# A change to a kernel

A Trainium2 kernel in Tile. Each change is traced through the code before it is run; then its result is given, and at the end why.

## The inputs

From the reference program:

~~~python
D_MODEL = 1024
BATCH = 1
SEQ = 1024
DEPTH = 1
N_MEM = 256
EPS = 1e-6
HEAD_DIM = 64
DIL_PATTERNS = ((128, 1), (512, 4), (2048, 16))
N_GROUPS = len(DIL_PATTERNS)
ATTN_SLOTS = 4
ATTN_HEADS = N_GROUPS * ATTN_SLOTS
ATTN_WIDTH = ATTN_HEADS * HEAD_DIM
ATTN_OUT = ATTN_SLOTS * HEAD_DIM
ROT_DIM = HEAD_DIM // 4
ROPE_THETA = 500000.0
CONV_WIDTH = 768
CONV_K = 3
MEM_HEADS = 4
MEM_HEAD_DIM = 128
MEM_WIDTH = MEM_HEADS * MEM_HEAD_DIM
N_BRANCH = 3
IN_SIZES = (ATTN_WIDTH, ATTN_WIDTH, ATTN_WIDTH, CONV_WIDTH, CONV_WIDTH, CONV_WIDTH,
            MEM_WIDTH, N_BRANCH * D_MODEL)
IN_COLS = sum(IN_SIZES)
IN_SPLITS = tuple(int(c) for c in np.cumsum(IN_SIZES)[:-1])
N_EXPERT_GROUPS = 4
EXPERTS_PER_GROUP = 8
N_EXPERTS = N_EXPERT_GROUPS * EXPERTS_PER_GROUP
TOP_K = 2
EXPERT_FF = 512
MOE_BLOCK = 256
kernel_name = 'hybrid_dilated_conv_mem_hmoe_block'
~~~

The reference program's inputs, by name, type and shape:

~~~text
x: float32 [1, 1024, 1024]
mem: float32 [1, 256, 1024]
positions: int32 [1, 1024]
g_mix: float32 [1, 1024]
g_mem: float32 [1, 1024]
w_in: float32 [1, 1024, 8192]
g_qn_attn: float32 [1, 64]
g_kn_attn: float32 [1, 64]
w_conv: float32 [1, 3, 768]
w_mem_kv: float32 [1, 1024, 1024]
g_qn_mem: float32 [1, 128]
g_kn_mem: float32 [1, 128]
w_proj_attn: float32 [1, 256, 1024]
w_proj_conv: float32 [1, 768, 1024]
w_proj_mem: float32 [1, 512, 1024]
w_out: float32 [1, 1024, 1024]
g_ffn: float32 [1, 1024]
w_router_group: float32 [1, 1024, 4]
b_router_group: float32 [1, 4]
w_router_expert: float32 [1, 1024, 32]
b_router_expert: float32 [1, 32]
w_gate: float32 [1, 32, 1024, 512]
w_up: float32 [1, 32, 1024, 512]
w_down: float32 [1, 32, 512, 1024]
~~~

## The kernel

This version passes the check below. Parts that the changes do not touch are left out, as marked.

~~~python
import math
from fractions import Fraction
from contextlib import ExitStack
import numpy as np
import concourse.bass as bass
import concourse.tile as tile
from concourse import mybir
from concourse.masks import make_identity
from concourse._compat import with_exitstack
F32 = mybir.dt.float32
F32R = mybir.dt.float32r
BF = mybir.dt.bfloat16
I32 = mybir.dt.int32
U32 = mybir.dt.uint32
AF = mybir.ActivationFunctionType
OP = mybir.AluOpType
# ... lines 17 to 19 left out
P = 128
S = 1024
D = 1024
NT = S // P
KT = D // P
# ... lines 25 to 32 left out
NE = 32
# ... lines 34 to 39 left out
class WStream:
    def __init__(self, nc, raw, hl, raw_bufs, hl_bufs):
# ... lines 42 to 44 left out
        self.n_raw = self.n_split = self.n_done = 0
    def add(self, shape, loads):
        self.specs.append((shape, loads))
        return len(self.specs) - 1
    def _load(self):
        i = self.n_raw
# ... lines 51 to 59 left out
        self.n_raw += 1
    def _split(self):
        i = self.n_split
        while self.n_raw <= i:
            self._load()
        r = self.raws.pop(i)
        n = r.shape[1]
        t = self.hl.tile([P, 2, 512], F32R, name="whl", tag="whl")
        self.nc.scalar.activation(t[:, 0, :n], r, AF.Copy)
        self.nc.vector.tensor_tensor(t[:, 1, :n], r, t[:, 0, :n].bitcast(F32), OP.subtract)
        self.parts[i] = t
        self.n_split += 1
        while self.n_raw < min(len(self.specs), self.n_split + self.raw_bufs):
            self._load()
    def start(self):
        while self.n_raw < min(len(self.specs), self.raw_bufs):
            self._load()
    def get(self, i):
        while self.n_split <= i:
            assert self.n_split < self.n_done + self.hl_bufs
            self._split()
        return self.parts[i]
    def done(self, i, k=1):
        assert i == self.n_done
        self.n_done += 1
        self.parts.pop(i)
        self.pump(k)
    def pump(self, k=1):
        while k > 0 and self.n_split < min(len(self.specs), self.n_done + self.hl_bufs):
            self._split()
            k -= 1
# ... lines 91 to 98 stand in the diff
        while True:
            for k, (t, _, fn) in enumerate(self.q):
                if all_ or t <= self.t:
                    self.q.pop(k)
                    fn()
# ... lines 104 to 118 stand in the diff
                      w_conv, w_mem_kv, g_qn_mem, g_kn_mem, w_proj_attn, w_proj_conv,
                      w_proj_mem, w_out, g_ffn, w_rg, b_rg, w_re, b_re, w_gate, w_up, w_down,
                      out):
    nc = tc.nc
    ctx.enter_context(tc.manual_schedule())
# ... lines 124 to 131 left out
    bigA = ctx.enter_context(tc.tile_pool(name="bigA", bufs=4))
    bigB = ctx.enter_context(tc.tile_pool(name="bigB", bufs=4))
    r8 = ctx.enter_context(tc.tile_pool(name="r8", bufs=6))
    m8 = ctx.enter_context(tc.tile_pool(name="m8", bufs=2))
    mm = ctx.enter_context(tc.tile_pool(name="mm", bufs=4, space=PSUM))
    tr = ctx.enter_context(tc.tile_pool(name="tr", bufs=2, space=PSUM))
    sm = ctx.enter_context(tc.tile_pool(name="sm", bufs=2, space=PSUM))
# ... lines 139 to 145 stand in the diff
        return bigA.tile([P, 2, 1024], dt, name=name, tag="a8")
    def b8(name, dt=F32):
        return bigB.tile([P, 2, 1024], dt, name=name, tag="b8")
    def bank(name="mmb"):
        return mm.tile([P, 512], F32, name=name, tag="mm")
# ... lines 151 to 154 left out
    def st(shape, name, dt=F32, bufs=None):
        return small.tile(shape, dt, name=name, tag=name, **({"bufs": bufs} if bufs else {}))
    def bc_rows(ap, n):
        return bass.AP(tensor=ap.tensor, offset=ap.offset, ap=[[0, P], [1, n]])
    def rsqrt(ss, n, inv_d):
        a = st([P, n], f"rq_a{n}")
        nc.vector.tensor_scalar(a, ss, inv_d, EPS, op0=OP.mult, op1=OP.add)
        y = st([P, n], f"rq_y{n}")
        nc.vector.tensor_scalar(y.bitcast(I32), a.bitcast(I32), -0.5, float(0x5F3759DF),
                                op0=OP.mult, op1=OP.add)
        t = st([P, n], f"rq_t{n}")
# ... lines 166 to 170 left out
    def rsqrt_pool(ss, n, inv_d):
        a, y, t = (st([P, n], f"rp_{c}{n}", bufs=1) for c in "ayt")
        nc.gpsimd.tensor_scalar(a, ss, inv_d, EPS, op0=OP.mult, op1=OP.add)
        nc.gpsimd.tensor_scalar(y.bitcast(I32), a.bitcast(I32), -0.5, float(0x5F3759DF),
# ... lines 175 to 183 left out
        nc.tensor.matmul(ps, lhsT=lh, rhs=rh, start=first, stop=False)
        nc.tensor.matmul(ps, lhsT=lh, rhs=rl, start=False, stop=False)
        nc.tensor.matmul(ps, lhsT=ll, rhs=rh, start=False, stop=last)
    def split(hi, lo, src, g=None):
        if g is None:
            nc.scalar.activation(hi, src, AF.Copy)
            nc.vector.tensor_tensor(lo, src, hi.bitcast(F32), OP.subtract)
        else:
            nc.scalar.activation(hi, src, AF.Copy, scale=g)
            nc.vector.scalar_tensor_tensor(lo, src, g, hi.bitcast(F32), op0=OP.mult, op1=OP.subtract)
# ... lines 194 to 252 left out
    hT = [r8.tile([P, 2, S], F32R, name=f"hT{k}", tag="r8") for k in range(6)]
# ... lines 254 to 275 left out
    at = ExitStack()
    atc = at.enter_context(tc.tile_pool(name="atc", bufs=1))
# ... lines 278 to 302 left out
    def rope_tables():
# ... lines 304 to 309 left out
        for j in range(8):
            nc.gpsimd.tensor_scalar(ang[:, :, j], pf, float(inv[j]), None, op0=OP.mult)
        two_pi = Fraction(62831853071795864769252867665590057683943387987502, 10 ** 49)
        MAGIC = 1.5 * 2.0 ** 23
        def parts(unit, bits, n):
            c, rem = [], unit
            for _ in range(n):
                q = Fraction(2) ** (math.floor(math.log2(float(rem))) - bits + 1)
                v = int(rem / q) * q
                c.append(float(v))
# ... lines 320 to 326 left out
        def turns(n, a, unit):
            nc.gpsimd.tensor_scalar(n, a, float(1 / unit), MAGIC, op0=OP.mult, op1=OP.add)
# ... lines 329 to 348 left out
        def sines():
            nc.vector.tensor_scalar(tt, ang, -1.0, None, op0=OP.mult)
            nc.vector.tensor_tensor(tt, ang, tt, OP.max)
            hp = float(np.float32(math.pi / 2))
            nc.vector.tensor_scalar(tt, tt, -1.0, hp, op0=OP.mult, op1=OP.add)
            nc.vector.tensor_scalar(tt, tt, float(math.pi / 2 - hp), None, op0=OP.add)
# ... lines 355 to 358 left out
    jp = atc.tile([P, 256], F32, name="jp")
    maskI = atc.tile([P, 256], F32, name="maskI")
    maskE = atc.tile([P, 128], F32, name="maskE")
    mask3 = atc.tile([P, 128], F32, name="mask3")
# ... lines 363 to 369 stand in the diff
    nc.gpsimd.dma_start(gqk[:, 1], bc_rows(g_kn_attn, HD))
    def att_consts():
        nc.gpsimd.iota(jp, pattern=[[1, 256]], base=0, channel_multiplier=-1,
                       allow_small_or_imprecise_dtypes=True)
# ... lines 374 to 377 left out
        nc.gpsimd.iota(par, pattern=[[1, 128]], base=128, channel_multiplier=-1)
        nc.vector.tensor_scalar(par, par, 1, None, op0=OP.bitwise_and)
        nc.vector.tensor_scalar(mask3, par, 0.0, None, op0=OP.is_equal)
        for m_ in (maskI, maskE, mask3):
            nc.vector.tensor_scalar(m_, m_, -1.0, -NEG, op0=OP.add, op1=OP.mult)
# ... lines 383 to 393 stand in the diff
        sq = smb("sq")
        nc.scalar.activation(sq, ps, AF.Square)
        ss = st([P, 8], "ss8")
        nc.vector.tensor_reduce(ss, sq.rearrange("p (h d) -> p h d", d=HD), AX.X, OP.add)
        y = rsqrt(ss, 8, 1.0 / HD)
        qn = atp.tile([P, 8, HD], F32, name="qn", tag="qn", bufs=3)
        nc.vector.tensor_tensor(qn, ps.rearrange("p (h d) -> p h d", d=HD),
                                y[:, :, None].to_broadcast([P, 8, HD]), OP.mult)
        qv = qn.rearrange("p (s h) d -> p s h d", s=2)
        nc.gpsimd.tensor_tensor(qv, qv, gqk[:, :, None, :].to_broadcast([P, 2, 4, HD]), OP.mult)
# ... lines 404 to 406 left out
        for o_, c in ((rA, 0), (rB, 1)):
            for s in range(2):
                nc.gpsimd.tensor_tensor(o_[:, :, s], rot[:, :, s],
                                        cs[:, c, t][:, None, :].to_broadcast([P, 8, 8]), OP.mult)
        nc.gpsimd.tensor_tensor(rot[:, :, 0], rA[:, :, 0], rB[:, :, 1], OP.subtract)
        nc.gpsimd.tensor_tensor(rot[:, :, 1], rA[:, :, 1], rB[:, :, 0], OP.add)
        def tp():
            if t == 0:
                qT[g], kT[g] = a8("qT"), a8("kT")
# ... lines 416 to 420 left out
            L = S // dil
            for c, dst in ((0, qT[g]), (1, kT[g])):
                for pr in range(2):
# ... lines 424 to 426 left out
                    if c == 0:
                        nc.scalar.activation(d, src, AF.Copy)
# ... lines 429 to 431 left out
        E.later(4 if t == 0 else lag.get(t, 3), tp)
    def qk_units(g):
        def unit(t):
            def u():
# ... lines 436 to 440 left out
                ps = bank()
                for kt in range(KT):
                    w = ws.get(W["qk", g][kt])
                    mm3(ps, hcols(kt, slice(t * P, (t + 1) * P)), (w[:, 0], w[:, 1]),
# ... lines 445 to 550 left out
    def softmax_unit(ps, nh, nk, mask, qt, h0, g):
        pt = atp.tile([P, 512], F32, name="pt", tag="pt", bufs=4)
        sg = statg[g]
        for h in range(nh):
            c = slice(h * nk, (h + 1) * nk)
            nc.vector.tensor_tensor_reduce(out=pt[:, c], in0=ps[h], in1=mask, scale=1.0,
                                           scalar=-3e38, op0=OP.add, op1=OP.max,
                                           accum_out=sg[:, qt, 0, h0 + h:h0 + h + 1])
        nb = st([P, 4], "nb")
        nc.vector.tensor_scalar(nb[:, :nh], sg[:, qt, 0, h0:h0 + nh], -0.125, None, op0=OP.mult)
        for h in range(nh):
            c = slice(h * nk, (h + 1) * nk)
            nc.scalar.activation(pt[:, c], pt[:, c], AF.Exp, bias=nb[:, h:h + 1], scale=0.125,
                                 accum_out=sg[:, qt, 1, h0 + h:h0 + h + 1])
        return pt
    def pT_of(pt):
# ... lines 567 to 570 left out
        nc.scalar.activation(r, p, AF.Copy)
        return r
    def att_units(g):
        dil = DILS[g]
        L = S // dil
# ... lines 576 to 578 left out
        og[g] = b8(f"og{g}")
        ov = og[g].rearrange("p a (i r) -> p a r i", r=dil)
        sel = lambda T_, h: T_[(h % 2) * 64:(h % 2 + 1) * 64, h // 2]
        def four():
            b_ = [bank(), bank()]
            return [b_[h % 2][:, (h // 2) * P:(h // 2 + 1) * P] for h in range(4)]
        def interior(r, i0, kt0, qt, pr):
            t0_ = r * L + i0
            def u():
                ps = [bank()[:, :256] for _ in range(2)]
# ... lines 589 to 594 left out
                def pv():
                    r_ = pT_of(pt)
                    def fin():
                        po = smb("po")
                        for h in range(2):
                            for kb in range(2):
                                c = (2 * h + kb) * P
                                nc.tensor.matmul(
                                    po[h * 64:(h + 1) * 64, :P],
                                    lhsT=v[:, kt0 + kb, (2 * pr + h) * 64:(2 * pr + h + 1) * 64],
# ... lines 605 to 611 stand in the diff
            base = r * L
            def u():
                ps = four()
                for h in range(4):
                    for s, (i0, kt_) in enumerate(((L - 64, kt_hi), (0, kt_lo))):
                        nc.tensor.matmul(ps[h][s * 64:(s + 1) * 64],
                                         lhsT=sel(q, h)[:, base + i0:base + i0 + 64],
# ... lines 619 to 621 left out
                def pv():
                    r_ = pT_of(pt)
                    def fin():
# ... lines 625 to 630 left out
                                    lhsT=v[:, kt_, h * 64:(h + 1) * 64],
                                    rhs=r_[:, h * P + s * 64:h * P + s * 64 + 64],
                                    start=True, stop=True)
                        pv_ = po[:, :256].rearrange("p (a c) -> p a c", a=2)
# ... lines 635 to 641 stand in the diff
            def u():
                ps = four()
                for h in range(4):
                    nc.tensor.matmul(ps[h],
# ... lines 646 to 648 left out
                def pv():
                    r_ = pT_of(pt)
                    def fin():
                        po = smb("po")
                        for h in range(4):
                            nc.tensor.matmul(
                                po[(h % 2) * 64:(h % 2 + 1) * 64, (h // 2) * P:(h // 2 + 1) * P],
                                lhsT=v[:, T, h * 64:(h + 1) * 64], rhs=r_[:, h * P:(h + 1) * P],
                                start=True, stop=True)
# ... lines 658 to 664 stand in the diff
            for s in range(7):
                for pr in range(2):
                    interior(0, 64 + 128 * s, s, s, pr)
            edge(0, 7, 0, 7)
# ... lines 669 to 692 left out
    def att_group(g, before, fillers, at):
        statg[g] = st([P, NT, 2, 4], "statg", bufs=2)
        for u in qk_units(g):
            E.unit(u)
        for u in before:
            E.unit(u)
        units = att_units(g)
        for i, u in enumerate(units):
            while at and at[0] == i:
                E.unit(fillers.pop(0))
                at.pop(0)
            E.unit(u)
        for u in fillers:
            E.unit(u)
        E.later(4, lambda: put_stats(g))
# ... lines 708 to 723 left out
        nc.scalar.activation(ee, ee, AF.Exp, scale=0.125)
# ... lines 725 to 730 left out
    def combine(ftp, ee, sel, oT1):
        fT = ftp.tile([12, S], F32, name="fT")
        for hf in range(2):
# ... lines 734 to 737 left out
            nc.scalar.activation(fT[:, hf * 512:(hf + 1) * 512], p[:12], AF.Copy)
        for pr in range(2):
            oT[pr] = b8("oT0", F32R) if pr == 0 else oT1
            for hf in range(2):
                def u(pr=pr, hf=hf):
                    o = slice(hf * 512, (hf + 1) * 512)
                    for g in range(3):
                        ps = bank()
# ... lines 746 to 751 left out
                    split(oT[pr][:, 0, o], oT[pr][:, 1, o], og[0][:, pr, o])
                E.later(1 + 2 * pr + hf, u)
    merged = []
    def gate_steps(chunks, jj, o, last, cuts=()):
        pg = bank()
# ... lines 757 to 767 left out
    def proj_mm(chunks, nk, zT, jj, o, last):
        pp = bank()
# ... lines 770 to 777 left out
    halves = [(jj, hf, slice(hf * 512, (hf + 1) * 512), jj == 1 and hf == 1)
              for jj in range(2) for hf in range(2)]
    def gate0(cb, jj, hf, o, last, raw=False, cuts=()):
# ... lines 781 to 784 left out
        def end():
            pg = next(g)
            if len(merged) <= cb:
                E.flush()
                merged.append(a8("merged"))
# ... lines 790 to 796 stand in the diff
        return [step] * len(cuts) + [end]
    def proj0(cb, jj, hf, o, last):
        def u():
            pp = proj_mm([W["proj0"][cb]], 2, oT, jj, o, last)
            m_ = merged[cb][:, jj, o]
            nc.vector.tensor_tensor(m_, pp, m_, OP.mult)
            ws.pump()
        E.unit(u)
    def project(b, nk, zT, tp_, mid=None, gates={}):
        for cb in range(4):
            gch, pch = W["proj", b][cb]
            for jj, hf, o, last in halves:
                def u(jj=jj, hf=hf, o=o, last=last, cb=cb, gch=gch, pch=pch):
                    pg = gates.pop((cb, jj, hf), None) or gate_mm(gch, jj, o, last)
                    sg = tp_.tile([P, 512], F32, name="sg", tag="sg")
                    nc.scalar.activation(sg, pg, AF.Sigmoid)
# ... lines 813 to 815 left out
                    m_ = merged[cb][:, jj, o]
                    nc.vector.tensor_tensor(sg, pp, sg, OP.mult)
                    nc.gpsimd.tensor_tensor(m_, m_, sg, OP.add)
                    ws.pump()
                E.unit(u)
# ... lines 821 to 832 left out
    att_group(1, v2[:4], v2[4:] + [mem_kv(k_, m_) for k_ in ("mk", "mv") for m_ in range(2)],
# ... lines 834 to 837 left out
    for u in sum(g0[4:6], []):
        E.unit(u)
    at.close()
    with tc.tile_pool(name="oT1p", bufs=1) as o1p:
        oT1 = o1p.tile([P, 2, S], F32R, name="oT1")
        with tc.tile_pool(name="ftp", bufs=1) as ftp:
            ee, sel = group_weights(ftp)
            for u in sum(g0[6:10], []):
                E.unit(u)
# ... lines 847 to 853 stand in the diff
        zT = [b8(f"zT{j}", F32R) for j in range(4)]
        zT += [zp.tile([P, 2, S], F32R, name=f"zT{j}", tag=f"zT{j}") for j in range(4, 6)]
        with tc.tile_pool(name="cvp", bufs=1) as cv:
            up = cv.tile([P, S + 2], F32, name="up")
            nc.vector.memset(up[:, 0:1], 0.0)
            nc.vector.memset(up[:, S + 1:S + 2], 0.0)
            for j in range(6):
                cxs = {}
                def cpart(s, hf, j=j):
                    ps = bank()
                    o = slice(hf * 512, (hf + 1) * 512)
# ... lines 865 to 871 left out
                    if s == 0:
                        cxs[hf] = cv.tile([P, 512], F32, name="cx", tag="cx", bufs=2)
                        nc.scalar.activation(cxs[hf], ps, AF.Copy)
# ... lines 875 to 877 left out
                    else:
                        y = cv.tile([P, 512], F32, name="yc", tag="cx", bufs=2)
                        nc.scalar.activation(y, up[:, hf * 512:hf * 512 + 512], AF.Copy,
                                             scale=wc[:, j, 0:1])
# ... lines 882 to 886 left out
                        split(zT[j][:, 0, o], zT[j][:, 1, o], y)
                    ws.pump(2)
                for s in (0, 2, 1):
                    for hf in range(2):
                        E.unit(lambda s=s, hf=hf: cpart(s, hf))
        with tc.tile_pool(name="pjc", bufs=2) as pj:
# ... lines 893 to 897 left out
    kvs = mp.tile([P, 2 * D], F32, name="kvs")
    nc.gpsimd.dma_start(kvs, kv_d)
    kmT = kvs[:, 0:D].rearrange("p (h m) -> p h m", h=4)
    vm = kvs[:, D:2 * D].rearrange("p (k c) -> p k c", k=2)
# ... lines 902 to 908 left out
        ps = bank()
# ... lines 910 to 926 left out
    def mem_s(t, qm):
# ... lines 928 to 938 left out
        def softmax():
            dns = []
            for hp in range(2):
                pt = mpt.tile([P, 512], F32, name="mpP", tag="mpP", bufs=4)
                dn = st([P, 2], "mdn")
                for h in range(2):
                    c = slice(h * 256, (h + 1) * 256)
                    nc.scalar.activation(pt[:, c], sps[hp][:, c], AF.Exp, bias=nbs[hp][:, h:h + 1],
                                         scale=msc, accum_out=dn[:, h:h + 1])
# ... lines 948 to 982 left out
    for t in range(NT + 3):
        def u(t=t):
# ... lines 985 to 988 left out
            if carry:
                mem_pv(*carry.pop())
# ... lines 991 to 993 left out
            soft = mem_s(a, qm) if qm is not None else None
# ... lines 995 to 1000 left out
            if b >= 0:
                mem_pv(b, 0, r_)
                carry.append((b, 1, mem_pT(b, 1)))
# ... lines 1004 to 1008 left out
        E.unit(u)
    mem_pv(*carry.pop())
    mps.close()
    def msplit(t):
        m_ = m8.tile([P, 2, KT, P], F32R, name="mt", tag="m8")
        for cb in range(4):
            c = slice(2 * cb, 2 * cb + 2)
            split(m_[:, 0, c], m_[:, 1, c], merged[cb][:, :, t * P:(t + 1) * P])
        return m_
# ... lines 1018 to 1020 left out
    post = ctx.enter_context(tc.tile_pool(name="post", bufs=1, side="right"))
    iob = post.tile([P, P], BF, name="iob")
    iot = post.tile([P, NE], F32, name="iot")
    tri = post.tile([P, P], BF, name="tri")
    ones = post.tile([P, P], BF, name="ones")
    pcol = post.tile([P, 1], F32, name="pcol")
    aux = post.tile([P, NT, 9], BF, name="aux")
    base = post.tile([P, 9], BF, name="base")
    prio = post.tile([P, 4], F32, name="prio")
    xe = [post.tile([P, D], F32, name=f"xe{i}") for i in range(2)]
    wts = post.tile([P, 2, NT], F32, name="wts")
    pos = post.tile([P, NT, NE], F32, name="pos")
# ... lines 1033 to 1039 stand in the diff
    br = post.tile([P, 36], F32, name="br")
    wr = op_.tile([P, KT, 36], F32, name="wr")
    gfT = op_.tile([P, KT], F32, name="gfT")
    gffn = op_.tile([P, D], F32, name="gffn")
    def router_loads():
# ... lines 1045 to 1049 left out
        nc.gpsimd.dma_start(gffn, bc_rows(g_ffn, D))
    def router_consts():
        nc.gpsimd.tensor_tensor(wr, wr, gfT[:, :, None].to_broadcast([P, KT, 36]), OP.mult)
        nc.gpsimd.memset(ones, 1.0)
        nc.gpsimd.memset(base, 0.0)
        nc.gpsimd.memset(base[:, 1:2], 0.5)
        for t_ in xe:
            nc.gpsimd.memset(t_, 0.0)
        nc.gpsimd.iota(jq[:, 0], pattern=[[1, P]], base=0, channel_multiplier=-1,
                       allow_small_or_imprecise_dtypes=True)
        nc.gpsimd.iota(jq[:, 1], pattern=[[1, P]], base=1, channel_multiplier=0,
                       allow_small_or_imprecise_dtypes=True)
        nc.gpsimd.tensor_copy(iob, jq[:, 1])
        nc.gpsimd.tensor_scalar(iot, jq[:, 1, :NE], -1.0, None, op0=OP.add)
        nc.gpsimd.tensor_scalar(tri, jq[:, 0], 0.0, None, op0=OP.is_ge)
        nc.gpsimd.tensor_scalar(pcol, jq[:, 0, 0:1], -1.0, None, op0=OP.mult)
        nc.gpsimd.tensor_copy(aux[:, :, 0], pcol.to_broadcast([P, NT]))
        nc.gpsimd.tensor_scalar(aux[:, :, 1], iot[:, :NT], -64.0, None, op0=OP.add)
        nc.gpsimd.tensor_scalar(prio, iot[:, 0:4], -1.0, 4.0, op0=OP.mult, op1=OP.add)
    E.later(4, router_loads)
    E.later(6, router_consts)
    project(2, 4, omT, pj, first_split, mgates)
    pjs.close()
    gu_v = [w.rearrange("e (p a) f -> e p (a f)", a=8) for w in (w_gate, w_up)]
    dn_v = w_down.rearrange("e (p a) d -> e p (a d)", a=4)
    class XStream:
# ... lines 1076 to 1082 stand in the diff
            if kind == "dn":
                return i
            self.chunks += [(i, 0), (i, 1)]
# ... lines 1086 to 1092 stand in the diff
            self.n_raw += 1
        def ahead(self):
            while self.n_raw < min(len(self.specs), self.n_rel + self.n_ahead):
                self.load()
        def piece(self, i):
            while self.n_raw <= i:
                self.load()
            return self.raws[i]
        def release(self, i):
            self.raws.pop(i)
            self.n_rel += 1
            self.ahead()
        def split(self, eng=None):
            r, h = self.chunks[self.n_split]
            src = self.piece(r)[:, h]
            t = c8.tile([P, 2, 1024], F32R, name="xhl", tag="xhl")
            nc.scalar.activation(t[:, 0], src, AF.Copy)
            (eng or nc.vector).tensor_tensor(t[:, 1], src, t[:, 0].bitcast(F32), OP.subtract)
            self.parts[self.n_split] = t
            self.n_split += 1
            if h == 1:
                self.release(r)
        def get(self, i):
            while self.n_split <= i:
                self.split()
            return self.parts[i]
        def done(self, i):
            assert i == self.n_done
            self.n_done += 1
            self.parts.pop(i)
            for _ in range(2):
# ... lines 1124 to 1130 stand in the diff
                              for i in range(2)], [])
    def plan_dn(e):
        XW["d", e] = [xs_.add("dn", dn_v[e][:, i * 2048:(i + 1) * 2048]) for i in range(2)]
    for e in range(NE):
        plan_gu(0, e)
# ... lines 1136 to 1141 left out
    plan_dn(NE - 1)
    class Routing:
        def __init__(self, pool):
            T = lambda name, sh, dt=F32: pool.tile(sh, dt, name=name)
# ... lines 1146 to 1149 left out
            self.M = T("Mh", [P, 2, NT, NE], BF)
            self.gmx = T("gmx", [P, NT])
            self.oh = T("oh", [P, NT, 4])
            self.em = None
        def top2(self, a, b):
            n = b - a
            b4, b48 = [P, n, 4], [P, n, 4, 8]
            l_, oh, em, gmx = lg[:, a:b], self.oh[:, a:b], self.em[:, a:b], self.gmx[:, a:b]
            bl = [P, n, 36]
            nc.vector.tensor_tensor(l_, l_, rsx[:, a:b, None].to_broadcast(bl), OP.mult)
            nc.vector.tensor_tensor(l_, l_, br[:, None, :].to_broadcast(bl), OP.add)
            nc.vector.tensor_reduce(gmx, l_[:, :, 0:4], AX.X, OP.max)
            nc.vector.tensor_tensor(oh, l_[:, :, 0:4], gmx[:, :, None].to_broadcast(b4), OP.is_ge)
            nc.vector.tensor_tensor(oh, oh, prio[:, None, :].to_broadcast(b4), OP.mult)
            gp = st([P, n], f"gp{n}", bufs=1)
            nc.vector.tensor_reduce(gp, oh, AX.X, OP.max)
            nc.vector.tensor_tensor(oh, oh, gp[:, :, None].to_broadcast(b4), OP.is_equal)
            nc.vector.tensor_scalar(oh, oh, -2.0 * NEG, NEG, op0=OP.mult, op1=OP.add)
            nc.vector.tensor_tensor(em, l_[:, :, 4:36].rearrange("p t (g e) -> p t g e", g=4),
                                    oh[:, :, :, None].to_broadcast(b48), OP.min)
# ... lines 1170 to 1176 left out
            for c in range(2):
                nc.vector.tensor_tensor(self.M[:, c, a:b], iot[:, None, :NE].to_broadcast([P, n, NE]),
                                        self.idf[:, a:b, c][:, :, None].to_broadcast([P, n, NE]),
                                        OP.is_equal)
            nc.vector.tensor_tensor(self.M[:, 0, a:b], self.M[:, 0, a:b], self.M[:, 1, a:b], OP.add)
        def ranks(self):
            M = self.M
            ps = smb("rank")
            rk = ps[:, :256].rearrange("p (t e) -> p t e", e=NE)
            nc.tensor.matmul(ps[:, :256], lhsT=tri, rhs=M[:, 0].rearrange("p t e -> p (t e)"),
                             start=True, stop=False)
            for i in range(NT - 1):
                nc.tensor.matmul(rk[:, i + 1:], lhsT=ones,
                                 rhs=M[:, 0, i][:, None, :].to_broadcast([P, NT - 1 - i, NE]),
                                 start=False, stop=(i == NT - 2))
            nc.vector.tensor_copy(aux[:, :, 2], self.idf[:, :, 0])
            nc.vector.tensor_tensor(pos, rk, M[:, 0], OP.mult)
        def rest(self):
            T = lambda name, sh: st(sh, name, bufs=1)
            pc = smb("count")
            for i in range(NT):
                nc.tensor.matmul(pc[:, :NE], lhsT=ones, rhs=self.M[:, 0, i], start=(i == 0),
                                 stop=(i == NT - 1))
            gd = T("gd", [P, NT, 4])
            nc.vector.tensor_tensor(gd, lg[:, :, 0:4], self.gmx[:, :, None].to_broadcast([P, NT, 4]),
                                    OP.subtract)
            nc.scalar.activation(self.ge, gd, AF.Exp)
            nc.vector.memset(nx, 0.0)
            for m_ in range(1, S // CAP):
                nc.vector.scalar_tensor_tensor(nx, pc[:, :NE], float(CAP * m_), nx, op0=OP.is_gt,
                                               op1=OP.add)
            tot = T("tot", [P, 1])
            nc.vector.tensor_reduce(tot, nx, AX.X, OP.add)
            nc.vector.tensor_copy(toti, tot)
            pg = T("pg", [P, NT])
            nc.vector.tensor_reduce(pg, self.ge, AX.X, OP.add)
            nc.vector.reciprocal(pg, pg)
            e2 = T("e2", [P, NT])
            nc.vector.tensor_tensor(e2, self.m8[:, :, 1], self.m8[:, :, 0], OP.subtract)
            nc.scalar.activation(e2, e2, AF.Exp)
            rs = T("rs", [P, NT])
            nc.vector.tensor_scalar(rs, e2, 1.0, None, op0=OP.add)
            nc.vector.reciprocal(rs, rs)
            nc.vector.tensor_tensor(wts[:, 0], pg, rs, OP.mult)
            nc.vector.tensor_tensor(wts[:, 1], wts[:, 0], e2, OP.mult)
            r = T("wrem", [P, 2, NT])
            nc.vector.tensor_copy(r, wts)
            for k in range(3):
                part = aux[:, :, 3 + 2 * k:5 + 2 * k].rearrange("p t c -> p c t")
                nc.vector.tensor_copy(part, r)
# ... lines 1227 to 1234 stand in the diff
            R = pool.tile([P, P], BF, name="R", tag="R", bufs=8)
            engs[i % len(engs)].tensor_scalar(R, iob, pos[:, i, e:e + 1], None, op0=OP.is_equal)
            RT[e].append(R)
    def pick_weight(w, c, flag):
        s2 = st([P, 2], "pw2", bufs=1)
        nc.vector.tensor_tensor(s2, c[:, 5:7], c[:, 7:9], OP.add)
        nc.vector.tensor_tensor(s2, s2, c[:, 3:5], OP.add)
        nf = st([P, 1], "pwn", bufs=1)
# ... lines 1243 to 1272 stand in the diff
            in_offset=bass.IndirectOffsetOnAxis(ap=idx[:, e:e + 1], axis=0),
            bounds_check=S - 1, oob_is_err=False)
    lg = post.tile([P, NT, 36], F32, name="lg")
    ssx = post.tile([P, NT, 2], F32, name="ssx")
    rsx = post.tile([P, NT], F32, name="rsx")
    x1 = [b8("x1") for _ in range(4)]
    for i in range(4):
        nc.sync.dma_start(x1[i], x[2 * i * P:2 * (i + 1) * P].rearrange("(a p) d -> p a d", p=P))
    def scale_rows(t, y):
        h2 = H2.pop(t)
        nc.scalar.activation(h2, h2, AF.Copy, scale=y)
        nc.scalar.dma_start(hbuf[t * P:(t + 1) * P], h2)
    H2 = {}
    def tail(t, hf):
        xr = x1[t // 2][:, t % 2]
        o = slice(hf * 512, (hf + 1) * 512)
        last = late.get("tile")
# ... lines 1290 to 1295 stand in the diff
                H2[t] = last[:, 0]
            else:
                H2[t] = op_.tile([P, D], F32, name="h2", tag="h2", bufs=2)
            nc.gpsimd.tensor_tensor(H2[t], xr, gffn, OP.mult)
        def norm(t0_):
            n = t + 1 - t0_
            ss = st([P, n], f"ss{n}")
            nc.vector.tensor_tensor(ss, ssx[:, t0_:t + 1, 0], ssx[:, t0_:t + 1, 1], OP.add)
            y = rsqrt(ss, n, 1.0 / D)
            nc.vector.tensor_copy(rsx[:, t0_:t + 1], y)
            def scale():
                for i in range(n):
                    scale_rows(t0_ + i, y[:, i:i + 1])
            return scale
        def tp():
# ... lines 1311 to 1315 left out
            for a in range(4):
                nc.tensor.transpose(p[:, a * P:(a + 1) * P],
                                    xr[:, hf * 512 + a * P:hf * 512 + (a + 1) * P], ident)
            nc.scalar.activation(xT, p, AF.Copy)
# ... lines 1320 to 1330 left out
    route = Routing(post)
    late = {}
    for hf in range(2):
        for t in range(NT):
            def u(t=t, hf=hf):
                nxt = (hf, t + 1) if t + 1 < NT else (hf + 1, 0)
                if nxt[0] < 2:
                    mts[nxt] = msplit(nxt[1])
                m_ = mts.pop((hf, t))
                ps = bank()
                for kt in range(KT):
                    w = ws.get(W["out", hf][kt])
                    mm3(ps, (m_[:, 0, kt], m_[:, 1, kt]), (w[:, 0], w[:, 1]),
# ... lines 1344 to 1346 left out
                    if kt == 2 and "tp" in late:
                        late["lgt"] = late.pop("tp")()
                    if kt == 5 and "lgt" in late:
                        late.pop("lgt")()
                        if "scale" in late:
                            late.pop("scale")()
                            if (hf, t) == (1, NT - 1):
                                while xs_.n_raw < 10:
                                    xs_.load(nc.scalar)
                xr = x1[t // 2][:, t % 2, hf * 512:(hf + 1) * 512]
                nc.vector.tensor_tensor(xr, ps, xr, OP.add)
# ... lines 1358 to 1360 left out
                if hf == 1 and t == 6:
                    late["scale"] = norm(6)
                    route.em = late["tile"][:, 1, 512:768].rearrange("p (t g e) -> p t g e", t=NT, g=4)
                    route.top2(0, 4)
                elif hf == 1 and t == 7:
                    late["norm"] = norm
                elif hf == 1 and t % 2:
                    late["scale"] = norm(t - 1)
                ws.pump()
                if (hf, t) == (0, 1):
                    for _ in range(6):
                        xs_.load()
            E.unit(u)
    E.flush()
# ... lines 1375 to 1377 left out
    c8 = c8s.enter_context(tc.tile_pool(name="c8", bufs=XHL))
    moe = c8s.enter_context(tc.tile_pool(name="moe", bufs=1))
    lgt = late["tp"]()
    for _ in range(2):
        xs_.split(nc.gpsimd)
    late["norm"](7)()
    lgt()
# ... lines 1385 to 1394 stand in the diff
    XT, G, ACT_, AT = {}, {}, {}, {}
    def xeT(e):
        v = xe[e % 2].rearrange("p (c a) -> p a c", a=KT)
        t = m8.tile([P, 2, KT, P], F32R, name="xT", tag="m8")
        for q in range(2):
            p = trb()
            for a in range(4):
                nc.tensor.transpose(p[:, a * P:(a + 1) * P], v[:, 4 * q + a], ident)
            pv = p.rearrange("p (a c) -> p a c", a=4)
            split(t[:, 0, 4 * q:4 * q + 4], t[:, 1, 4 * q:4 * q + 4], pv)
        XT[e] = t
    def proj_e(k, e, mid=None):
        ps = bank()
        t = XT[e]
        for a in range(KT):
            if a == 4 and mid:
                mid()
            ch = XW["gu"[k], e][a // 2]
            w = xs_.get(ch)
            c = slice((a % 2) * 512, (a % 2 + 1) * 512)
            mm3(ps, (t[:, 0, a], t[:, 1, a]), (w[:, 0, c], w[:, 1, c]), a == 0, a == KT - 1)
            if a % 2:
                xs_.done(ch)
        return ps
    def gate_e(e):
        ps = proj_e(0, e, (lambda: actT_e(e - 1)) if e else None)
        G[e] = moe.tile([P, EFF], F32, name="gs", tag="gs")
        nc.scalar.activation(G[e], ps, AF.Silu)
    def up_e(e):
        ps = proj_e(1, e)
        ACT_[e] = G.pop(e)
        nc.vector.tensor_tensor(ACT_[e], ps, ACT_[e], OP.mult)
        XT.pop(e)
    def actT_e(e):
        v = ACT_.pop(e).rearrange("p (c a) -> p a c", a=4)
# ... lines 1430 to 1432 left out
        t = moe.tile([P, 4, P], F32, name="aT", tag="aT")
        nc.scalar.activation(t, p.rearrange("p (a c) -> p a c", a=4), AF.Copy)
        AT[e] = t
    def down_e(e):
        t = AT.pop(e)
        ps = [bank(), bank()]
        for i in range(2):
            pc_ = XW["d", e][i]
            w = xs_.piece(pc_)
            for a in range(2):
                for h in range(2):
# ... lines 1444 to 1474 stand in the diff
            gather(e)
        if e + 1 < NE:
# ... lines 1477 to 1525 stand in the diff
        op_ = ov.enter_context(tc.tile_pool(name="ovf", bufs=1))
        T = lambda name, sh, dt=F32: op_.tile(sh, dt, name=name)
        cum = T("cum", [P, NE])
        cu2 = T("cu2", [P, NE])
        nc.vector.tensor_copy(cum, nx)
        for k_ in (1, 2, 4, 8, 16):
            nc.vector.tensor_copy(cu2, cum)
            nc.vector.tensor_tensor(cum[:, k_:], cu2[:, k_:], cu2[:, :NE - k_], OP.add)
        xo = T("o_xe", [P, D])
        nc.gpsimd.memset(xo, 0.0)
        acc = T("o_acc", [P, D])
# ... lines 1537 to 1543 left out
        with tc.For_i(0, n_ovf, 1):
            lt = T("o_lt", [P, NE])
# ... lines 1546 to 1548 left out
            oh = T("o_oh", [P, NE])
            nc.vector.tensor_scalar(oh, iot[:, :NE], eb[:, 0:1], None, op0=OP.is_equal)
            nc.vector.tensor_tensor(lt, cum, nx, OP.subtract)
            nc.vector.tensor_tensor(lt, lt, oh, OP.mult)
# ... lines 1553 to 1555 left out
            nc.vector.tensor_scalar(bs, bs, float(CAP), float(CAP), op0=OP.mult, op1=OP.add)
            pe_ = T("o_pe", [P, NT, NE])
            nc.vector.tensor_tensor(pe_, pos, oh[:, None, :].to_broadcast([P, NT, NE]), OP.mult)
# ... lines 1559 to 1562 left out
            nc.tensor.matmul(ps[:, 0:9], lhsT=ones, rhs=base, start=True, stop=False)
            for i in range(NT):
                R = op_.tile([P, P], BF, name="o_R", tag="o_R", bufs=2)
                nc.vector.tensor_scalar(R, iob, pc_[:, i:i + 1], None, op0=OP.is_equal)
                nc.tensor.matmul(ps[:, 0:9], lhsT=R, rhs=aux[:, i], start=False, stop=(i == NT - 1))
            t1 = T("o_t1", [P, 1])
            t2 = T("o_t2", [P, 1])
            sl = T("o_sl", [P, 9])
            nc.vector.tensor_copy(sl, ps[:, 0:9])
            nc.vector.scalar_tensor_tensor(t1, sl[:, 1:2], float(P), sl[:, 0:1], op0=OP.mult,
                                           op1=OP.add)
            gi = T("o_gi", [P, 1], I32)
            nc.vector.tensor_copy(gi, t1)
            nc.vector.tensor_tensor(t2, sl[:, 2:3], eb, OP.not_equal)
# ... lines 1577 to 1583 left out
            nc.gpsimd.indirect_dma_start(
                out=acc, out_offset=None, in_=out,
                in_offset=bass.IndirectOffsetOnAxis(ap=gi[:, 0:1], axis=0),
                bounds_check=S - 1, oob_is_err=False)
            nc.gpsimd.indirect_dma_start(
                out=xo, out_offset=None, in_=hbuf,
                in_offset=bass.IndirectOffsetOnAxis(ap=gi[:, 0:1], axis=0),
                bounds_check=S - 1, oob_is_err=False)
# ... lines 1592 to 1598 left out
            def rows(src, h, n):
                t = m8.tile([P, 2048], F32, name="o_w", tag="m8")
                nc.gpsimd.indirect_dma_start(
                    out=t, out_offset=None, in_=src,
                    in_offset=bass.IndirectOffsetOnAxis(ap=wi[:, h:h + 1], axis=0),
                    bounds_check=NE * P * 2 - 1, oob_is_err=False)
                return t.rearrange("p (a f) -> p a f", a=n)
            gu = []
# ... lines 1607 to 1646 left out
def kernel(**inputs):
# ... lines 1648 to 1652 left out
    for name in _INS:
        a = np.ascontiguousarray(inputs[name])
        arrays[f"in_{name}_dram"] = a
        args.append(nc.dram_tensor(f"in_{name}_dram", a.shape, mybir.dt.from_np(a.dtype),
                                   kind="ExternalInput").ap())
    for i, (shape, dtype) in enumerate(_OUTS):
        dt = mybir.dt.from_np(np.dtype(dtype))
        args.append(nc.dram_tensor(f"out_{i}_dram", shape, dt, kind="ExternalOutput").ap())
# ... lines 1661 to 1664 left out
~~~

## The check

Each version is built for the chip and then run in the instruction-level simulator with its race detector on. The run must end, and the outputs must be finite and agree with the reference within bounds. A version can fail by a data race, a semaphore race, a deadlock, NaN or inf, wrong values, a read of memory that it has not written, or a refusal by the build. The simulator fills memory that was never written with NaN and refuses most reads of bytes that still belong to an earlier tile. Tile gives a tile its slot at its first write; tiles of one tag take their slots in the order in which the code first writes them, while other ready work may be reordered; a deadlock over slots is found when the kernel is built. The race detector takes semaphore waits and drains, with what follows from them, as order. Queue order serves between TensorE's matmuls and transposes, except in the row-tile case below; on another engine it does not order a compute instruction's write after an earlier compute instruction's read, whatever the distance. It also counts as data races, when nothing orders them, two engines on one PSUM bank and 32-partition quadrant, reads included; two matmuls from different row tiles of one tiling mode into one bank and quadrant; and two Pool instructions in which different Q7 cores both read or both write the same 16 partitions, the cores being counted from each operand's start partition. A wait on an engine's compute instruction covers its earlier compute instructions. Most reads of SBUF or PSUM bytes last written under another tensor's name are refused, padding included.

## Change 1, to the kernel above

~~~diff
--- before.py
+++ after.py
@@ -91,8 +91,7 @@
 class Emit:
     def __init__(self):
         self.t = 0
-        self.q = []
-        self.hooks = []
+        self.q, self.a = [], []
     def later(self, n, fn):
         self.q.append((self.t + n, len(self.q), fn))
     def _due(self, all_=False):
@@ -104,15 +103,19 @@
                     break
             else:
                 return
+    def ahead(self, n, fn):
+        self.a.append((self.t + n, fn))
     def unit(self, fn):
+        while self.a and self.a[0][0] <= self.t:
+            self.a.pop(0)[1]()
         fn()
         self.t += 1
         self._due()
-        for h in self.hooks:
-            h()
     def flush(self):
-        while self.q:
+        while self.q or self.a:
             self.t += 1
+            while self.a:
+                self.a.pop(0)[1]()
             self._due()
 @with_exitstack
 def tile_hybrid_block(ctx, tc, x, mem, positions, g_mix, g_mem, w_in, g_qn_attn, g_kn_attn,
@@ -139,7 +142,6 @@
     dram = ctx.enter_context(tc.tile_pool(name="dram", bufs=1, space=DRAM))
     stat_d = dram.tile([S, 3, 8], F32, name="stat_d")
     hbuf = dram.tile([S, D], F32, name="hbuf")
-    ybuf = dram.tile([2 * S, D], F32, name="ybuf")
     kv_d = dram.tile([P, 2 * D], F32, name="kv_d")
     E = Emit()
     def a8(name, dt=F32):
@@ -363,7 +365,6 @@
     mtmp = atc.tile([P, 256], F32, name="mtmp")
     par = atc.tile([P, 128], I32, name="par")
     gkm = atc.tile([P, MH], F32, name="gkm")
-    zero = atc.tile([P, 256], F32, name="zero")
     wc = const.tile([P, 6, 3], F32, name="wc")
     gqk = atc.tile([P, 2, HD], F32, name="gqk")
     nc.gpsimd.dma_start(gqk[:, 0], bc_rows(g_qn_attn, HD))
@@ -383,11 +384,8 @@
         nc.gpsimd.dma_start(gkm, bc_rows(g_kn_mem, MH))
         for kk in range(3):
             nc.gpsimd.dma_start(wc[:, :, kk], w_conv[0, kk].rearrange("(j p) -> p j", p=P))
-        nc.gpsimd.memset(zero, 0.0)
         nc.scalar.activation(st([P, 1], "nb1", bufs=1), ident[:, 0:1], AF.Exp)
-        for i in range(2 * S // P):
-            nc.sync.dma_start(ybuf[i * P:(i + 1) * P].rearrange("p (a c) -> p a c", a=4),
-                              zero[:, None, :].to_broadcast([P, 4, 256]))
+    PVLAG = (2, 2, 2)
     qT, kT, vv, statg = {}, {}, {}, {}
     def qk_chain(g, t, ps):
         dil = DILS[g]
@@ -605,7 +603,7 @@
                                     rhs=r_[:, c:c + P], start=(kb == 0), stop=(kb == 1))
                         nc.vector.tensor_copy(ov[:, pr, r, i0:i0 + P], po[:, :P])
                     E.later(1, fin)
-                E.later(3, pv)
+                E.ahead(PVLAG[g], pv)
                 ws.pump()
             units.append(u)
         def edge(r, kt_hi, kt_lo, qt):
@@ -635,7 +633,7 @@
                         nc.vector.tensor_copy(ov[:, :, r, L - 64:L], pv_[:, :, :64])
                         nc.vector.tensor_copy(ov[:, :, r, 0:64], pv_[:, :, 64:])
                     E.later(1, fin)
-                E.later(3, pv)
+                E.ahead(PVLAG[g], pv)
                 ws.pump()
             units.append(u)
         def diag(T):
@@ -658,7 +656,7 @@
                         nc.vector.tensor_copy(ov[:, :, T, :],
                                               po[:, :256].rearrange("p (a i) -> p a i", a=2))
                     E.later(1, fin)
-                E.later(3, pv)
+                E.ahead(PVLAG[g], pv)
                 ws.pump()
             units.append(u)
         if g == 0:
@@ -790,7 +788,7 @@
             m_ = merged[cb][:, jj, o]
             if raw:
                 nc.scalar.activation(m_, pg, AF.Copy)
-                E.later(12, lambda: nc.scalar.activation(m_, m_, AF.Sigmoid))
+                E.later(40, lambda: nc.scalar.activation(m_, m_, AF.Sigmoid))
             else:
                 nc.scalar.activation(m_, pg, AF.Sigmoid)
             ws.pump()
@@ -847,7 +845,7 @@
             combine(ftp, ee, sel, oT1)
             for u in sum(g0[10:], []):
                 E.unit(u)
-            assert not E.q
+            assert not (E.q or E.a)
         for g_ in gate_units:
             proj0(*g_)
     with tc.tile_pool(name="zp", bufs=1) as zp:
@@ -1033,7 +1031,7 @@
     toti = post.tile([P, 1], I32, name="toti")
     nx = post.tile([P, NE], F32, name="nx")
     idx = post.tile([P, NE], I32, name="idx")
-    yrow = post.tile([P, NE], I32, name="yrow")
+    lw = post.tile([P, NE], F32, name="lw")
     ops = ExitStack()
     op_ = ops.enter_context(tc.tile_pool(name="op", bufs=1, side="right"))
     jq = op_.tile([P, 2, P], F32, name="jq")
@@ -1076,7 +1074,7 @@
         def __init__(self, ahead, bufs):
             self.n_ahead, self.bufs = ahead, bufs
             self.specs, self.raws, self.chunks, self.parts = [], {}, [], {}
-            self.n_raw = self.n_rel = self.n_split = self.n_done = 0
+            self.n_raw = self.n_rel = self.n_split = self.n_done = self.n_gu = 0
         def add(self, kind, src):
             self.specs.append((kind, src))
             i = len(self.specs) - 1
@@ -1086,7 +1084,10 @@
             return [len(self.chunks) - 2, len(self.chunks) - 1]
         def load(self, queue=nc.sync):
             kind, src = self.specs[self.n_raw]
-            pool, tag = (r8, "r8") if kind == "gu" else (bigA, "a8")
+            pool, tag = (bigA, "a8")
+            if kind == "gu":
+                pool, tag = (r8, "r8") if self.n_gu % 10 < 6 else (bigB, "b8")
+                self.n_gu += 1
             t = pool.tile([P, 2, 1024], F32, name="xw", tag=tag)
             queue.dma_start(t.rearrange("p a f -> p (a f)"), src)
             self.raws[self.n_raw] = t
@@ -1124,7 +1125,7 @@
                 if self.n_split < min(len(self.chunks), self.n_done - 1 + self.bufs):
                     self.split()
     XHL = 6
-    xs_ = XStream(10, XHL)
+    xs_ = XStream(14, XHL)
     XW = {}
     def plan_gu(k, e):
         XW["gu"[k], e] = sum([xs_.add("gu", gu_v[k][e][:, i * 2048:(i + 1) * 2048])
@@ -1227,8 +1228,6 @@
                 if k < 2:
                     nc.vector.tensor_tensor(r, r, part, OP.subtract)
     RT = {}
-    LAST = (NE - 2, NE - 1)
-    REL, LW = {}, {}
     def slot_rows(pool, e, engs):
         RT[e] = []
         for i in range(NT):
@@ -1243,30 +1242,22 @@
         nc.vector.tensor_scalar(nf, flag, -1.0, 1.0, op0=OP.mult, op1=OP.add)
         nc.vector.tensor_tensor(nf, nf, s2[:, 0:1], OP.mult)
         nc.vector.scalar_tensor_tensor(w, flag, s2[:, 1:2], nf, op0=OP.mult, op1=OP.add)
-    def slots(e):
+    def slots(e, weights=True, rows=True):
         v = smb("slots")
-        n = 9 if e in LAST else 3
-        nc.tensor.matmul(v[:, :n], lhsT=ones, rhs=base[:, :n], start=True, stop=False)
+        o, n = (0 if rows else 2), (9 if weights else 2)
+        nc.tensor.matmul(v[:, o:n], lhsT=ones, rhs=base[:, o:n], start=True, stop=False)
         for i, R in enumerate(RT.pop(e)):
-            nc.tensor.matmul(v[:, :n], lhsT=R, rhs=aux[:, i, :n], start=False, stop=(i == NT - 1))
+            nc.tensor.matmul(v[:, o:n], lhsT=R, rhs=aux[:, i, o:n], start=False, stop=(i == NT - 1))
         es = slice(e, e + 1)
         c = st([P, 9], "slc", bufs=1)
-        nc.vector.tensor_copy(c[:, :n], v[:, :n])
-        nc.vector.scalar_tensor_tensor(idx[:, es], c[:, 1:2], float(P), c[:, 0:1], op0=OP.mult,
-                                       op1=OP.add)
-        t1 = st([P, 1], "sl1", bufs=1)
-        t2 = st([P, 1], "sl2", bufs=1)
-        nc.vector.scalar_tensor_tensor(t1, c[:, 1:2], float(P), c[:, 0:1], op0=OP.mult, op1=OP.add)
-        nc.vector.tensor_tensor(t2, c[:, 2:3], iot[:, es], OP.not_equal)
-        if e in LAST:
-            rel = st([P, NT], "rel", bufs=2)
-            nc.vector.tensor_scalar(rel, iot[:, :NT], -float(P), 1.0, op0=OP.mult, op1=OP.add)
-            nc.vector.tensor_scalar(rel, rel, t1[:, 0:1], None, op0=OP.add)
-            w = st([P, 1], "lw", bufs=2)
-            pick_weight(w, c, t2)
-            REL[e], LW[e] = rel, w
-            return
-        nc.vector.scalar_tensor_tensor(yrow[:, es], t2, float(S), t1, op0=OP.mult, op1=OP.add)
+        nc.vector.tensor_copy(c[:, o:n], v[:, o:n])
+        if rows:
+            nc.vector.scalar_tensor_tensor(idx[:, es], c[:, 1:2], float(P), c[:, 0:1], op0=OP.mult,
+                                           op1=OP.add)
+        if weights:
+            t2 = st([P, 1], "sl2", bufs=1)
+            nc.vector.tensor_tensor(t2, c[:, 2:3], iot[:, es], OP.not_equal)
+            pick_weight(lw[:, es], c, t2)
     def gather(e):
         nc.gpsimd.indirect_dma_start(
             out=xe[e % 2], out_offset=None, in_=hbuf,
@@ -1290,6 +1281,7 @@
         sq = smb("sq")
         nc.scalar.activation(sq, xr[:, o], AF.Square, accum_out=ssx[:, t, hf:hf + 1])
         if hf == 1:
+            nc.sync.dma_start(out[t * P:(t + 1) * P], xr)
             if t == NT - 1:
                 H2[t] = m8.tile([P, 2, 1024], F32, name="late", tag="m8")[:, 0]
             elif t == NT - 2:
@@ -1385,10 +1377,10 @@
     route.top2(4, NT)
     route.ranks()
     slot_rows(moe, 0, (nc.vector, nc.vector, nc.vector, nc.gpsimd))
-    slots(0)
+    slots(0, weights=False)
     gather(0)
     slot_rows(moe, 1, (nc.vector,))
-    slots(1)
+    slots(1, weights=False)
     gather(1)
     for _ in range(XHL - 2):
         xs_.split()
@@ -1444,31 +1436,12 @@
                     nc.tensor.matmul(ps[h], lhsT=t[:, 2 * i + a], rhs=w[:, a, h * 512:(h + 1) * 512],
                                      start=(i == 0 and a == 0), stop=(i == 1 and a == 1))
             xs_.release(pc_)
-        if e in LAST:
-            y = c8.tile([P, 2, 1024], F32R, name="yhl", tag="xhl")
-            for h in range(2):
-                o = slice(h * 512, (h + 1) * 512)
-                split(y[:, 0, o], y[:, 1, o], ps[h], LW[e][:, 0:1])
-            YL[e] = y
-            return
         y = moe.tile([P, D], F32, name="ye", tag="ye", bufs=2)
         for h in range(2):
-            nc.scalar.activation(y[:, h * 512:(h + 1) * 512], ps[h], AF.Copy)
+            nc.scalar.activation(y[:, h * 512:(h + 1) * 512], ps[h], AF.Copy, scale=lw[:, e:e + 1])
         nc.gpsimd.indirect_dma_start(
-            out=ybuf, out_offset=bass.IndirectOffsetOnAxis(ap=yrow[:, e:e + 1], axis=0),
-            in_=y, in_offset=None, bounds_check=2 * S - 1, oob_is_err=False)
-    YL, OH = {}, {}
-    def token_rows(e):
-        OH[e] = c8.tile([P, 2, 1024], F32R, name="oh", tag="xhl")[:, 0]
-        for i in range(NT):
-            nc.gpsimd.tensor_scalar(OH[e][:, i * P:(i + 1) * P], iob, REL[e][:, i:i + 1], None,
-                                    op0=OP.is_equal)
-    Y2 = []
-    def load_y():
-        for t in range(NT):
-            y2 = r8.tile([P, 2, D], F32, name="y2", tag="r8")
-            nc.sync.dma_start(y2, ybuf.rearrange("(c t p) d -> t p c d", c=2, p=P)[t])
-            Y2.append(y2)
+            out=out, out_offset=bass.IndirectOffsetOnAxis(ap=idx[:, e:e + 1], axis=0),
+            in_=y, in_offset=None, bounds_check=S - 1, oob_is_err=False, compute_op=OP.add)
     def rows_of(e):
         if e < NE:
             slots(e)
@@ -1477,49 +1450,21 @@
             slot_rows(moe, e + 1, (nc.gpsimd,))
     slot_rows(moe, 2, (nc.gpsimd,))
     xeT(0)
+    route.rest()
     rows_of(2)
-    route.rest()
     for e in range(NE):
-        if e == NE - 1:
-            load_y()
         gate_e(e)
+        if e < 2:
+            slot_rows(moe, e, (nc.gpsimd,))
+            slots(e, rows=False)
         if e + 1 < NE:
             xeT(e + 1)
             rows_of(e + 3)
         if e:
             down_e(e - 1)
         up_e(e)
-    token_rows(NE - 2)
     actT_e(NE - 1)
-    token_rows(NE - 1)
-    def add_y(t, c, act):
-        o, y, w = x1[t // 2][:, t % 2], Y2[t][:, c], wts[:, c, t:t + 1]
-        if act:
-            nc.scalar.activation(y, y, AF.Copy, scale=w)
-            nc.gpsimd.tensor_tensor(o, o, y, OP.add)
-        else:
-            nc.vector.scalar_tensor_tensor(o, y, w, o, op0=OP.mult, op1=OP.add)
-    for t in range(3):
-        for c in range(2):
-            add_y(t, c, False)
     down_e(NE - 1)
-    for t in range(3, NT):
-        add_y(t, 0, True)
-    for t in range(NT):
-        o = x1[t // 2][:, t % 2]
-        if t >= 3:
-            add_y(t, 1, False)
-        for h in range(2):
-            c = slice(h * 512, (h + 1) * 512)
-            ps = bank()
-            k = 0
-            for e in LAST:
-                for part in range(2):
-                    nc.tensor.matmul(ps, lhsT=OH[e][:, t * P:(t + 1) * P], rhs=YL[e][:, part, c],
-                                     start=(k == 0), stop=(k == 2 * len(LAST) - 1))
-                    k += 1
-            nc.vector.tensor_tensor(o[:, c], o[:, c], ps, OP.add)
-        nc.sync.dma_start(out[t * P:(t + 1) * P], o)
     c8s.close()
     def overflow():
         ov = ExitStack()
~~~

### Trace

**Step 1. The hunks in order.**
- `Emit` loses `hooks` and gains list `a` with `ahead`; `unit` and `flush` serve it.
- DRAM tile `ybuf`, SBUF tile `zero`, their memset and zeroing DMAs go. `PVLAG` is new.
- Three `E.later(3, pv)` become `E.ahead(PVLAG[g], pv)`: tag `pt` (bufs=4), PSUM `po`.
- The raw sigmoid moves from 12 units later to 40; the assert covers `E.a`.
- `yrow` becomes `lw` [P, 32] F32.
- `XStream` gains `n_gu`; of each ten gu pieces, six take `r8`, four take `b8`; ahead goes from 10 to 14.
- `slots` gains `weights`, `rows` and column range `o:n`; `LAST`, `REL`, `LW` go.
- `tail` stores `xr` to `out` when hf == 1.
- The early `slots(0)` and `slots(1)` skip weights.
- `down_e` scales by `lw` and scatter-adds into `out`; `token_rows`, `load_y`, `add_y` go.
- `route.rest()` moves before `rows_of(2)`; the loop adds `slot_rows` and `slots(e, rows=False)` for e < 2.

**Step 2. Emit and pv timing.** A unit at count t registers pv for t+2. Before, `later(3)` ran it after unit t+2, since `self.t` was then t+3. Now `unit` runs it before unit t+2's own code. At most units t and t+1 have an outstanding `pt`. An edge or diag unit takes one `pt`, with bufs=4. `fin` follows by `E.later(1, fin)`. `flush` empties `a` before `_due`, and loops while either list is filled. No early read of `pt` appears: pv comes after its softmax in program order. Whether a remaining use of `E.hooks` exists is in lines left out.

**Step 3. Sigmoid at 40.** Can `proj0` multiply raw gates? `end` calls `E.flush()` whenever a new `cb` is appended, which runs pending sigmoids. `proj0` runs after `assert not (E.q or E.a)`, so a leftover would stop the trace rather than give wrong values. The choice of raw units is left out; g0[10:] includes the first gate of a later `cb`, which flushes. Nothing printed shows a leftover.

**Step 4. Weight stream in b8.** The four `b8` slots are held by `x1`. The first six gu pieces go to `r8`; the seventh takes the slot of `x1[0]`, whose last readers are the hf=1 tails of tiles 0 and 1. Its load comes at (1, 7) at the earliest, after those tails. With two pieces per projection, ten loads hold at most four `b8` tiles. `x1[3]` is last read by tile 7's tail work, which precedes the MoE loop. No wait cycle appears in the printed order; plan lines 1136 to 1141 are left out.

**Step 5. Column ranges in slots.** With `weights=False`, o=0 and n=2: v[:, 0:2] comes from `base[:, 0:2]` and aux columns 0 and 1, written by `router_consts`. Only c[:, 0:2] is read, for `idx`. With `rows=False`, o=2 and n=9: columns 2 to 8 are written and `pick_weight` reads 3 to 8, `t2` reads 2. Column 2 is written in `ranks`, 3 to 8 in `rest`. Is `rest` ahead of the first full `slots`? Yes: `route.rest()` now precedes `rows_of(2)`. `lw` columns 0 and 1 are written in trips e=0 and e=1, before `down_e(0)` (in trip 1, after `slots(1, rows=False)`) and `down_e(1)` in trip 2. Uninitialised reads do not arise here.

**Step 6. The scatter-add into out.** Empty slots: base column 1 is 0.5 on 128 partitions, sum 64, so idx = 64·128 = 8192, above S-1 = 1023, and the row is dropped. A filled slot gets i-64+64 = i, so the token row is 128·i+p. Each token appears once per expert, so one DMA has no repeated row. The Trainium skill's DMA page warns that an accumulate loses another write landing between its read and its write, unless the earlier DMA's semaphore is waited on. Successive experts may hit the same token, and the early `out` stores overlap too. All go through the same AP `out`, for which Tile emits dependency waits. The issuing engine is `nc.gpsimd`, as accumulation requires. This closes on the tracked write-after-write.

**Step 7. The R slots.** `R = pool.tile([P, P], BF, name="R", tag="R", bufs=8)`: eight slots, and one `slot_rows` takes NT = 8 of them. How many sets are live at once?
- `slot_rows(0)`, `slots(0)`: 8 taken, then read.
- `slot_rows(1)`, `slots(1)`: the same.
- `slot_rows(moe, 2, …)`: 8 taken. `rows_of(2)` runs `slots(2)`, reading them, then `gather(2)`, then `slot_rows(moe, 3, …)`, since 3 < 32. All 8 slots now belong to RT[3], and `slots(3)` has not been written yet.
- Trip e=0: `gate_e(0)`, then the new `slot_rows(moe, 0, (nc.gpsimd,))`. It wants eight more R tiles.

The first new R needs the slot of RT[3][0]. That tile's last reader is the matmul `lhsT=R` in `slots(3)`, reached only in `rows_of(e + 3)`, after `slots(0, rows=False)` and `xeT(1)`.

**Step 8. Does the cycle close?** Pool's R write for expert 0 waits for the `slots(3)` matmuls. On TensorE those stand behind `slots(0, rows=False)`, whose matmuls have that unwritten R as `lhsT`. The Trainium skill's TensorE page says matmuls start and complete in program order; only LDWEIGHTS is pulled ahead, so the queue cannot pass the blocked matmul. R(0) waits on slots(3), which waits behind slots(0), which waits on R(0): a cycle.

Could reordering break it? Moving the `slots(3)` matmuls ahead of those of `slots(0)` would: their `v` could take the second `sm` bank. The kernel enters `tc.manual_schedule()`, though, which points to the written order being kept. Trip e=1 repeats the shape with RT[4] outstanding and `slot_rows(moe, 1)`. The old code never had two sets alive: each `slot_rows` followed the `slots` reading the previous set.

**Step 9. Remaining places.** `ACT` scale `lw[:, e:e + 1]` is a [P, 1] operand, legal with PSUM input. `ye` has bufs=2 and its reader is the DMA. `token_rows` no longer takes `xhl` slots. Closed.

**Step 10. Weighing.** The certain-looking fault is the over-subscription of tag `R`: sixteen live tiles against eight slots, with the release of the old set written after the use of the new. It is met while building, before any value is computed, so it ranks above the residual doubt about DRAM ordering on `out`. The forecast is a deadlock over slots, with the remaining chance lying in a scheduler that hoists `slots(3)`.

Verdict before the run: it deadlocks (chance of passing: 8 in 100).

### Result

The version deadlocked.

~~~text
DeadlockException: Deadlock detected!
Tile R_10098 (needed by I-10099, InstTensorScalarPtr from kernel.py::1235) is waiting for a slot of tag 'R' (without tag= or offset=, a tile's tag is its name) of pool 'moe' (bufs=8); all of that tag's slots are held by R_10044, R_10046, R_10048, R_10050, R_10052, R_10054, R_10056, R_10058.
Tile xw_10201 (needed by I-10202, InstDMACopy from kernel.py::1092) is waiting for a slot of tag 'a8' of pool 'bigA' (bufs=4); all of that tag's slots are held by xw_9758, xw_9760, xw_9762, xw_9764.
If the tiles on a line above must be live at the same time, raise bufs= for their tag or give some of them another tag.
  line 1606, in kernel: with _tile.TileContext(nc) as tc:
~~~

## Trying a fix

Steps 7 and 8 hold. R_10098 is the first tile of the new `slot_rows(moe, e, ...)` in trip 0; R_10044 to R_10058 are RT[3], freed only by `slots(3)`. The rebuild must fall between `slots(e + 3)` and `slot_rows(moe, e + 4, ...)`, keeping eight tiles; trip 1 likewise.

~~~diff
--- before.py
+++ after.py
@@ -1447,4 +1447,7 @@
             slots(e)
             gather(e)
+        if 3 <= e < 5:
+            slot_rows(moe, e - 3, (nc.gpsimd,))
+            slots(e - 3, rows=False)
         if e + 1 < NE:
             slot_rows(moe, e + 1, (nc.gpsimd,))
@@ -1455,7 +1458,4 @@
     for e in range(NE):
         gate_e(e)
-        if e < 2:
-            slot_rows(moe, e, (nc.gpsimd,))
-            slots(e, rows=False)
         if e + 1 < NE:
             xeT(e + 1)
~~~

Each R set is now read by its `slots` before the next is written, so eight slots suffice and no space is added. `lw` columns 0 and 1 are still written before `down_e(0)` and `down_e(1)`. The waiting `a8` load likely clears once `down_e(0)` can run. What remains is whatever the deadlock hid: the `b8` stream, or ordering between the `out` stores and the accumulating scatters. These look tracked, so passing is likelier than not. Chance of passing: 77 in 100.

The patched version passed the check.

The run confirms that alternating the sets within eight slots ends the deadlock; the patched version was not run on a chip. The patch cures the fault and keeps the change. Its cost is that in trips 0 and 1 the rebuilt set and its weights come after `gather(e + 3)` and before the set for expert e + 4. The reading of the `a8` wait was a guess; the pass fits it, since that pool was left alone. The try's "must" is too strong: both rebuilds, each followed by its `slots`, could also stand ahead of the loop, after `slots(2)` and before `slot_rows(moe, 3, ...)`, since `route.rest()` already precedes them.

## Why change 1 failed

The code decides this. A slot of tag `R` comes free only after the last matmul that reads its tile, so with `bufs=8` and `NT` = 8 a set's reader must not stand behind a reader of the next set; here `slots(3)` stands behind `slots(0, rows=False)`. Before the change each `slot_rows` followed the `slots` that read the set before it; that alternation protected the tag. The `a8` wait was likely a consequence, with `down_e` never reached.

On a chip. The build stops while the instructions are being ordered, so no program exists and nothing reaches a chip.

The trace in hindsight. The forecast was right, and steps 7 and 8 decided it. Step 8 rested on a guess that `tc.manual_schedule()` keeps the written order; the result shows that no reordering rescued the build. Steps 2, 3 and 4 left parts on unprinted lines (`hooks`, the raw gates, the planning order). The patched version keeps those changes and the scatter-add into `out`, so their open doubts are settled for the check only. Step 8's repeat in trip 1 is gone from the patched version, because there too the weight set is rebuilt only after `slots(4)`.

To carry over. When a change adds a second producer of a tag that is sized for one set, list the sets in written order and check, slot by slot, that the last reader of the tile that holds the slot does not stand behind a reader of the tile that waits for it. Where the sets must be live together, the tag needs more slots, or some of the tiles need another tag.
